# A change to a kernel

A Trainium2 kernel in Tile. Each change is traced through the code before it is run; then its result is given, and at the end why.

## The inputs

From the reference program:

~~~python
D_MODEL = 1024
BATCH = 1
SEQ = 1024
DEPTH = 2
HEAD_DIM = 64
SB_HEADS = 8
SB_WIDTH = SB_HEADS * HEAD_DIM
NSA_HEADS = 8
NSA_KV_HEADS = 2
NSA_GROUP = NSA_HEADS // NSA_KV_HEADS
NSA_WIDTH = NSA_HEADS * HEAD_DIM
NSA_KV_WIDTH = NSA_KV_HEADS * HEAD_DIM
CMP_LEN = 32
CMP_STRIDE = 16
CMP_HIDDEN = 128
SLC_BLOCK = 64
SLC_TOPK = 8
WINDOW = 256
Q_BLOCK = 128
ROPE_THETA = 10000.0
EPS = 1e-6
NEG = -1e30
FORCE = 1e4
IN_SIZES = (SB_WIDTH, SB_WIDTH, SB_WIDTH, SB_WIDTH,
            NSA_WIDTH, NSA_KV_WIDTH, NSA_KV_WIDTH, NSA_KV_WIDTH, NSA_KV_WIDTH, NSA_KV_WIDTH, NSA_KV_WIDTH,
            NSA_WIDTH, 3 * NSA_HEADS, D_MODEL, D_MODEL)
N_IN = sum(IN_SIZES)
kernel_name = "hybrid_stickbreaking_nsa_adaln"
_drawn_inputs = setup_inputs
def setup_inputs(seed: int = 0) -> dict:
    key = jax.random.key(seed)
    ks = jax.random.split(key, 24)
    L, D, d = DEPTH, D_MODEL, HEAD_DIM
    nrm = lambda k, shape, s: jax.random.normal(k, shape, jnp.float32) * s
    return {
        "x": nrm(ks[0], (BATCH, SEQ, D), 1.0),
        "c": nrm(ks[1], (BATCH, D), 1.0),
        "ada_w": nrm(ks[2], (L, D, 3 * D), 0.5 * D ** -0.5),
        "ada_b": nrm(ks[3], (L, 3 * D), 0.01),
        "norm_g": 1.0 + nrm(ks[4], (L, D), 0.02),
        "w_in": nrm(ks[5], (L, D, N_IN), D ** -0.5),
        "q_norm_g": 1.0 + nrm(ks[6], (L, d), 0.02),
        "kc_norm_g": 1.0 + nrm(ks[7], (L, d), 0.02),
        "ks_norm_g": 1.0 + nrm(ks[8], (L, d), 0.02),
        "kw_norm_g": 1.0 + nrm(ks[9], (L, d), 0.02),
        "cmp_pe_k": nrm(ks[10], (L, CMP_LEN, d), 0.1),
        "cmp_w1_k": nrm(ks[11], (L, CMP_LEN * d, CMP_HIDDEN), (CMP_LEN * d) ** -0.5),
        "cmp_w2_k": nrm(ks[12], (L, CMP_HIDDEN, d), CMP_HIDDEN ** -0.5),
        "cmp_pe_v": nrm(ks[13], (L, CMP_LEN, d), 0.1),
        "cmp_w1_v": nrm(ks[14], (L, CMP_LEN * d, CMP_HIDDEN), (CMP_LEN * d) ** -0.5),
        "cmp_w2_v": nrm(ks[15], (L, CMP_HIDDEN, d), CMP_HIDDEN ** -0.5),
        "w_proj_a": nrm(ks[16], (L, SB_WIDTH, D), SB_WIDTH ** -0.5),
        "w_proj_b": nrm(ks[17], (L, NSA_WIDTH, D), NSA_WIDTH ** -0.5),
        "w_out": nrm(ks[18], (L, D, D), D ** -0.5),
    }
def setup_inputs(seed=0):
    import zlib
    import numpy as np
    out = dict(_drawn_inputs(seed))
    spreads = {}
    factors = {'ada_b': 8.0,
     'norm_g': 8.0,
     'q_norm_g': 8.0,
     'kc_norm_g': 8.0,
     'ks_norm_g': 8.0,
     'kw_norm_g': 8.0,
     'cmp_pe_k': 8.0,
     'cmp_w1_k': 5.159,
     'cmp_w2_k': 4.986,
     'cmp_pe_v': 8.0}
    for name, (base, spread) in spreads.items():
        noise = np.random.default_rng([zlib.crc32(name.encode()), seed]).standard_normal(out[name].shape)
        drawn = base * np.exp(spread * noise) if base else spread * noise
        out[name] = __import__('jax').numpy.asarray(drawn.astype(out[name].dtype))
    for name, factor in factors.items():
        out[name] = (out[name] * factor).astype(out[name].dtype)
    return out
~~~

## The kernel

This version passes the check below. Parts that the changes do not touch are left out, as marked.

~~~python
import numpy as np
import concourse.bass as bass
from concourse import mybir
F32 = mybir.dt.float32
F32R = mybir.dt.float32r
BF16 = mybir.dt.bfloat16
I32 = mybir.dt.int32
AF = mybir.ActivationFunctionType
ALU = mybir.AluOpType
AX = mybir.AxisListType
PSUM = bass.MemoryType.PSUM
DRAM = bass.MemoryType.DRAM
P = 128
S = 1024
D = 1024
KD = D // P
NT = S // P
HD = 64
NEG = -1e30
EPS = 1e-6
N_IN = 5912
SBQ, SBK, SBV, SBZ = 0, 512, 1024, 1536
NQ, KC, VC, KS, VS, KW, VW = 2048, 2560, 2688, 2816, 2944, 3072, 3200
NZ, NG, MA, MB = 3328, 3840, 3864, 4888
CONST_COLS = {}
def make_consts():
    parts = []
    def put(name, a):
        a = np.asarray(a, np.float32).reshape(P, -1)
        start = sum(x.shape[1] for x in parts)
        CONST_COLS[name] = (start, start + a.shape[1])
        parts.append(a)
# ... lines 33 to 52 left out
    half = HD // 2
    freq = (10000.0 ** (-np.arange(half, dtype=np.float64) / half)).astype(np.float32)
    def table(pos):
        ang = (pos.astype(np.float32)[..., None] * freq).astype(np.float32).astype(np.float64)
        return np.cos(ang).astype(np.float32), np.sin(ang).astype(np.float32)
# ... lines 58 to 65 left out
CONSTS = make_consts()
NCONST = CONSTS.shape[1]
class Trunk:
    def __init__(self, tc, I, O, depth=2, dbg=None):
        self.tc, self.nc, self.I, self.O, self.depth = tc, tc.nc, I, O, depth
        self.dbg = dbg or {}
        self.n = 0
        self.fill = []
        self.debt = 0.0
        self.clock, self.seq, self.later = 0.0, 0, []
        self.plan, self.at, self.loaded = [], 0, {}
        self.tail = 0.1
        self.nsa_ratio = 1.05
        self.sb_ratio = 1.5
    def tl(self, pool, shape, dt, tag, **k):
        self.n += 1
        return pool.tile(list(shape), dt, tag=tag, name=f"{tag}_{self.n}", **k)
    def cst(self, name):
        a, b = CONST_COLS[name]
        return self.consts[:, a - P:b - P]
    def load_consts(self):
        nc = self.nc
        nc.sync.dma_start(self.consts, self.I["consts"][:, P:])
        nc.vector.tensor_copy(self.identb, self.ident)
        nc.vector.tensor_copy(self.mask["m_strict"], self.cst("m_strict"))
        nc.vector.tensor_copy(self.mask["m_causal"], self.cst("b_win")[:, 256:384])
    def split(self, src, hi, lo):
        nc = self.nc
        nc.scalar.copy(hi, src)
        nc.vector.tensor_tensor(lo, src, hi.bitcast(F32), ALU.subtract)
# ... lines 96 to 129 left out
    def split_raw(self, raw):
        n = raw.shape[2]
        w = self.tl(self.wpool, [P, 2, 2, 280], F32R, "w", bufs=6)
        self.split(raw, w[:, 0, :, :n], w[:, 1, :, :n])
        return w
    def load_group(self, srcs, ncols):
        return [self.split_raw(raw) for raw in self.load_raw(srcs, ncols)]
    def mm3_gen(self, ps, pairs, cost):
        nc = self.nc
        n = len(pairs)
        for x, ((lh, ll), (rh, rl)) in enumerate(pairs):
            nc.tensor.matmul(ps, lh, rh, start=(x == 0), stop=False)
            yield cost
            nc.tensor.matmul(ps, lh, rl, start=False, stop=False)
            yield cost
            nc.tensor.matmul(ps, ll, rh, start=False, stop=(x == n - 1))
            yield cost
    def t_pairs(self, w, u, half, act, ks=range(KD)):
        hi, lo = act[half]
        return [((w[k // 2][:, 0, k % 2, u * P:u * P + P], w[k // 2][:, 1, k % 2, u * P:u * P + P]),
                 (hi[:, k, :], lo[:, k, :])) for k in ks]
    def n_pairs(self, w, t, act, ncols):
        hi, lo = act[t // 4]
        sl = slice(t % 4 * P, t % 4 * P + P)
        return [((hi[:, k, sl], lo[:, k, sl]),
                 (w[k // 2][:, 0, k % 2, :ncols], w[k // 2][:, 1, k % 2, :ncols])) for k in range(KD)]
    def t_unit(self, w, u, half, act, ks=range(KD)):
        ps = self.tl(self.pproj, [P, 512], F32, "proj", bufs=2)
        self.run_gen(self.mm3_gen(ps, self.t_pairs(w, u, half, act, ks), 0.213))
        return ps
    def n_unit(self, w, t, act, ncols):
        ps = self.tl(self.pproj, [P, 512], F32, "proj", bufs=2)[:, :ncols]
        self.run_gen(self.mm3_gen(ps, self.n_pairs(w, t, act, ncols), 0.000417 * ncols))
        return ps
    def tick(self, us):
        self.clock += us
        while self.later and self.later[0][0] <= self.clock:
            self.later.pop(0)[2]()
    def defer(self, us, f):
        self.seq += 1
        self.later.append((self.clock + us, self.seq, f))
        self.later.sort(key=lambda x: x[:2])
    def flush(self):
        while self.later:
            self.clock = max(self.clock, self.later[0][0])
            self.later.pop(0)[2]()
    def run_gen(self, gen):
        for c in gen:
            self.tick(c)
    def prefetch(self, n=1):
        for x in range(self.at, self.at + n):
            if x < len(self.plan) and x not in self.loaded:
                self.loaded[x] = self.plan[x]()
    def take(self, ahead=1):
        self.prefetch(1 + ahead)
        self.at += 1
        return self.loaded.pop(self.at - 1)
    def pump(self, us):
        self.debt += us
        while self.debt > 0 and self.fill:
            try:
                c = next(self.fill[0][1])
                self.debt -= c
                self.tick(c)
            except StopIteration:
                self.fill.pop(0)
        if not self.fill:
            self.debt = 0.0
    def drain_fill(self, kind=None):
        while any(kind in (None, k) for k, _ in self.fill):
            self.run_gen(self.fill.pop(0)[1])
        self.debt = 0.0
    def run_jobs(self, jobs, ratio):
        for n in range(len(jobs) + 1):
            B = jobs[n - 1][1] if n else []
            A = jobs[n][0] if n < len(jobs) else []
            us = (jobs[n - 1][2] if n else 2.0) * ratio
            merged = []
            for x in range(max(len(A), len(B))):
                merged += A[x:x + 1] + B[x:x + 1]
            for f in merged:
                f()
                self.pump(us * (1 - self.tail) / len(merged))
            self.pump(us * self.tail)
    def run(self):
        tc, nc, I = self.tc, self.nc, self.I
        with tc.tile_pool(name="const", bufs=1) as cp, \
                tc.tile_pool(name="big", bufs=1) as self.big, \
                tc.tile_pool(name="wpool", bufs=1) as self.wpool, \
                tc.tile_pool(name="stage", bufs=2) as self.stage, \
                tc.tile_pool(name="lay", bufs=1) as self.lay, \
                tc.tile_pool(name="dram", bufs=1, space=DRAM) as self.dram, \
                tc.tile_pool(name="pproj", bufs=1, space=PSUM) as self.pproj, \
                tc.tile_pool(name="psc", bufs=1, space=PSUM) as self.psc, \
                tc.tile_pool(name="ptr", bufs=1, space=PSUM) as self.ptr, \
                tc.tile_pool(name="pav", bufs=1, space=PSUM) as self.pav:
            self.consts = self.tl(cp, [P, NCONST - P], F32, "consts")
            self.ident = self.tl(cp, [P, P], F32, "ident")
            nc.sync.dma_start(self.ident, I["consts"][:, 0:P])
            self.ones = self.tl(cp, [P, P], F32, "ones")
            nc.vector.memset(self.ones, 1.0)
# ... lines 231 to 242 left out
    def silu_c(self, pool):
        nc = self.nc
        c = self.tl(pool, [P, KD], F32, "c")
        nc.sync.dma_start(c, self.I["c"].rearrange("o (k p) -> p (o k)", p=P))
        sg = self.tl(pool, [P, KD], F32, "csg")
        nc.scalar.activation(sg, c, AF.Sigmoid)
        nc.vector.tensor_tensor(sg, sg, c, ALU.mult)
        return sg
    def mod_part(self, pool, l, part, sc, tag, steps):
        nc = self.nc
        acc = self.tl(pool, [P, D], F32, tag, bufs=1)
        def step(k):
            a = self.tl(pool, [P, D], F32, "ada", bufs=2)
            nc.sync.dma_start(a, self.I["ada_w"][l, k * P:(k + 1) * P, part * D:(part + 1) * D])
            if k == 0:
                nc.vector.tensor_scalar(acc, a, sc[:, 0:1], None, ALU.mult)
            else:
                nc.vector.scalar_tensor_tensor(acc, a, sc[:, k:k + 1], acc, ALU.mult, ALU.add)
# ... lines 261 to 263 left out
    def mod_cols(self, acc, pool=None, tag="proj", bufs=2, k0=0, k1=KD):
        ps = self.tl(pool or self.pproj, [P, 512], F32, tag, bufs=bufs)
        for k in range(k0, k1):
            self.nc.tensor.matmul(ps[:, k:k + 1], acc[:, k * P:(k + 1) * P], self.ones[:, 0:1], start=True, stop=True)
        return ps[:, 0:KD]
    def mod_ab(self, l, pool, steps):
        nc, I = self.nc, self.I
        sc = self.silu_c(pool)
        B = self.tl(self.lay, [P, KD], F32, "Bcol", bufs=2)
        A = self.tl(self.lay, [P, KD], F32, "Acol", bufs=2)
        ab = self.tl(pool, [P, 2, KD], F32, "adab")
        gn = self.tl(pool, [P, KD], F32, "gn")
        nc.sync.dma_start(ab, I["ada_b"][l, 0:2 * D].rearrange("(s k p) -> p s k", p=P, s=2))
        nc.sync.dma_start(gn, I["norm_g"][l].rearrange("(k p) -> p k", p=P))
        self.mods[l] = (A, B)
        def fin(part, ps):
            if part == 1:
                nc.vector.scalar_tensor_tensor(A, ps, 1.0, ab[:, 1], ALU.add, ALU.add)
                nc.vector.tensor_tensor(A, A, gn, ALU.mult)
            else:
                nc.vector.tensor_tensor(B, ps, ab[:, 0], ALU.add)
        acc = [self.mod_part(pool, l, part, sc, f"acc{part}", steps) for part in (1, 0)]
        def cols():
            for part, x in zip((1, 0), acc):
                fin(part, self.mod_cols(x))
        return cols
    def mod_gate(self, l, pool, steps):
        nc, I = self.nc, self.I
        sc = self.silu_c(pool)
        gate = self.tl(self.lay, [P, D], F32, "gate")
        nc.sync.dma_start(gate, I["ada_b"][l, 2 * D:3 * D].partition_broadcast(P))
        acc = self.mod_part(pool, l, 2, sc, "acc2", steps)
        def rows():
            for h in range(2):
                ps = self.tl(self.pproj, [P, 512], F32, "proj", bufs=2)
                nc.tensor.matmul(ps, self.ones, acc[:, h * 512:(h + 1) * 512], start=True, stop=True)
                nc.vector.tensor_tensor(gate[:, h * 512:(h + 1) * 512], ps, gate[:, h * 512:(h + 1) * 512], ALU.add)
        return gate, rows
    def act_half(self, half):
        return (self.tl(self.big, [P, KD, 512], F32R, f"acthi{half}"),
                self.tl(self.big, [P, KD, 512], F32R, f"actlo{half}"))
    def norm_rows(self, pool, xs, tag, on_pool=False):
        nc = self.nc
        n = len(xs)
        ss = self.tl(pool, [P, n], F32, tag + "ss")
        for t, x in enumerate(xs):
            junk = self.tl(pool, [P, D], BF16, "junk")
            nc.scalar.activation(junk, x, AF.Square, accum_out=ss[:, t:t + 1])
        r = self.rsqrt(pool, ss, n, 1.0 / D, tag, on_pool)
        for t, x in enumerate(xs):
            nc.vector.tensor_scalar(x, x, r[:, t:t + 1], None, ALU.mult)
    def norm_t(self, xs, k):
        ps = self.tl(self.ptr, [P, 512], F32, "tr", bufs=2)
        for t in range(4):
            self.nc.tensor.transpose(ps[:, t * P:(t + 1) * P], xs[t][:, k * P:(k + 1) * P], self.ident)
        return ps
    def modulate(self, pool, src, a, b, hi, lo, bufs=2, on_scalar=False):
        nc = self.nc
        h = self.tl(pool, [P, 512], F32, "h32", bufs=bufs)
        if on_scalar:
            nc.scalar.activation(h, src, AF.Identity, scale=a, bias=b)
            nc.scalar.copy(hi, h)
        else:
            nc.vector.tensor_scalar(h, src, a, b, ALU.mult, ALU.add)
            nc.scalar.activation(hi, src, AF.Identity, scale=a, bias=b)
        return lambda: nc.vector.tensor_tensor(lo, h, hi.bitcast(F32), ALU.subtract)
    def norm_first(self):
        tc, nc, I = self.tc, self.nc, self.I
        rope = self.open_rope(0)
        with tc.tile_pool(name="norm0", bufs=1, reuse_waits="tile") as pool:
            A = self.tl(self.lay, [P, KD], F32, "Acol", bufs=2)
            B = self.tl(self.lay, [P, KD], F32, "Bcol", bufs=2)
            ab = self.tl(pool, [P, 2, KD], F32, "adab")
            gn = self.tl(pool, [P, KD], F32, "gn")
            ada = {}
            acc = [self.tl(pool, [P, D], F32, f"acc{part}") for part in range(2)]
            def load_x(half):
                xs = []
                for t in range(4):
                    x = self.tl(pool, [P, D], F32, "x", bufs=4)
                    nc.sync.dma_start(x, I["x"][(half * 4 + t) * P:(half * 4 + t + 1) * P, :])
                    xs.append(x)
                return xs
            def load_ada(part):
                for k in range(KD):
                    a = self.tl(pool, [P, D], F32, "ada", bufs=4)
                    nc.sync.dma_start(a, I["ada_w"][0, k * P:(k + 1) * P, part * D:part * D + D])
                    ada[part, k] = a
            def add(part, k0, k1):
                for k in range(k0, k1):
                    if k == 0:
                        nc.vector.tensor_scalar(acc[part], ada[part, k], sc[:, 0:1], None, ALU.mult)
                    else:
                        nc.vector.scalar_tensor_tensor(acc[part], ada[part, k], sc[:, k:k + 1], acc[part],
                                                       ALU.mult, ALU.add)
            def square(half, t, on_scalar=True):
                junk = self.tl(pool, [P, D], BF16, "junk")
                s = ss[half][:, t:t + 1]
                if on_scalar:
                    nc.scalar.activation(junk, xs[half][t], AF.Square, accum_out=s)
                else:
                    nc.vector.tensor_tensor_reduce(junk, xs[half][t], xs[half][t], 1.0, 0.0, ALU.mult, ALU.add, s)
            def mm(half, k):
                hi, lo = act[half]
                for u in range(2):
                    for x, (l, r) in enumerate(((0, hi), (0, lo), (1, hi))):
                        nc.tensor.matmul(ps[half][u], w[k // 2][:, l, k % 2, u * P:u * P + P], r[:, k],
                                         start=(k == 0 and x == 0), stop=(k == KD - 1 and x == 2))
            def chunks(half, src, between):
                hi, lo = act[half]
# ... lines 374 to 384 left out
            sc = self.silu_c(pool)
            nc.sync.dma_start(ab, I["ada_b"][0, 0:2 * D].rearrange("(s k p) -> p s k", p=P, s=2))
            nc.sync.dma_start(gn, I["norm_g"][0].rearrange("(k p) -> p k", p=P))
            xs = [load_x(0)]
            ss = [self.tl(pool, [P, 4], F32, f"ss{h}") for h in range(2)]
# ... lines 390 to 404 left out
            nc.vector.scalar_tensor_tensor(A, p1, 1.0, ab[:, 1], ALU.add, ALU.add)
            nc.vector.tensor_tensor(A, A, gn, ALU.mult)
            raws = list(self.plan.pop(0)())
            load_ada(0)
            add(0, 0, KD)
            w = [self.split_raw(x) for x in raws[:2]]
            for h in range(0, KD, 4):
                pb = self.mod_cols(acc[0], self.pav if h else self.psc, "av" if h else "sc", 1 if h else 3, h, h + 4)
                nc.vector.tensor_tensor(B[:, h:h + 4], pb[:, h:h + 4], ab[:, 0, h:h + 4], ALU.add)
            w += [self.split_raw(x) for x in raws[2:]]
            xs.append(load_x(1))
            nr = {}
            def newton():
                nr[1] = self.rsqrt(pool, ss[1], 4, 1.0 / D, "nr1")
            def scale(t):
                if t % 2:
                    nc.scalar.mul(xs[1][t], xs[1][t], nr[1][:, t:t + 1])
                else:
                    nc.vector.tensor_scalar(xs[1][t], xs[1][t], nr[1][:, t:t + 1], None, ALU.mult)
            chunks(0, lambda k: raw0[:, k], {
                0: [lambda: square(1, 0)], 1: [lambda: square(1, 1, False)], 2: [lambda: square(1, 2)],
                3: [lambda: square(1, 3, False), newton], 6: [lambda: scale(0), lambda: scale(1)],
                7: [lambda: scale(2), lambda: scale(3)]})
            chunks(1, lambda k: self.norm_t(xs[1], k), {})
            self.load_consts()
            rope()
        self.mods[0] = (A, B)
        self.first = ps
        return act
    def norm_half(self, l, pool, x4, half):
        nc = self.nc
        A, B = self.mods[l]
        xs = [x4[:, t] for t in range(4)]
        self.norm_rows(pool, xs, "nr")
        hi, lo = self.act_half(half)
        def chunk(k):
            self.modulate(pool, self.norm_t(xs, k), A[:, k:k + 1], B[:, k:k + 1], hi[:, k], lo[:, k])()
        for k in range(KD):
            self.defer(6.0 + 1.0 * k, lambda k=k: chunk(k))
        return hi, lo
    def rope_table(self, pool, l, names, cos, sin, nt, tag):
        nc = self.nc
        kinds = len(names)
        g = self.tl(pool, [P, kinds, HD], F32, tag + "g")
        for x, (nm, scale) in enumerate(names):
            nc.sync.dma_start(g[:, x], self.I[nm][l].partition_broadcast(P))
            if scale != 1.0:
                nc.gpsimd.tensor_scalar(g[:, x], g[:, x], scale, None, ALU.mult)
        rt = self.tl(pool, [P, 2, nt, kinds, HD], F32, tag + "t")
        cos = cos.rearrange("p (t d) -> p t d", d=32)
        sin = sin.rearrange("p (t d) -> p t d", d=32)
        gn = self.tl(pool, [P, 2, HD], F32, "gn")[:, :kinds]
        nc.gpsimd.tensor_scalar(gn, g, -1.0, None, ALU.mult)
        for x in range(kinds):
            g1 = g[:, x:x + 1, 0:32].to_broadcast([P, nt, 32])
            g2 = g[:, x:x + 1, 32:64].to_broadcast([P, nt, 32])
            n2 = gn[:, x:x + 1, 32:64].to_broadcast([P, nt, 32])
            nc.gpsimd.tensor_tensor(rt[:, 0, :, x, 0:32], cos, g1, ALU.mult)
            nc.gpsimd.tensor_tensor(rt[:, 0, :, x, 32:64], cos, g2, ALU.mult)
            nc.gpsimd.tensor_tensor(rt[:, 1, :, x, 0:32], sin, n2, ALU.mult)
            nc.gpsimd.tensor_tensor(rt[:, 1, :, x, 32:64], sin, g1, ALU.mult)
        return rt
    def open_rope(self, l):
        self.rope_pool = self.tc.tile_pool(name=f"rope{l}", bufs=1, reuse_waits="tile")
        pool = self.rope_pool.__enter__()
        def tables():
            rk = self.rope_table(pool, l, (("ks_norm_g", 1.0), ("kw_norm_g", 1.0)),
                                 self.cst("cos"), self.cst("sin"), NT, "rk")
            rq = self.rope_table(pool, l, (("q_norm_g", HD ** -0.5),), self.cst("cos"), self.cst("sin"), NT, "rq")
            rc = self.rope_table(pool, l, (("kc_norm_g", 1.0),), self.cst("cos_c"), self.cst("sin_c"), 1, "rc")
            self.rope = (rk, rq, rc)
        return tables
    def rope_raw(self, pool, ps, rt, t, kinds, ss, tag, bufs):
        nc = self.nc
        nh = ps.shape[1] // HD
        per = nh // kinds
        x = self.tl(pool, [P, nh, HD], F32, tag + "x", bufs=2)
        nc.scalar.copy(x, ps.rearrange("p (h d) -> p h d", d=HD))
        t1 = self.tl(pool, [P, nh, HD], F32, tag + "t1", bufs=2)
        nc.scalar.activation(t1, x, AF.Square)
        nc.vector.tensor_reduce(ss, t1, AX.X, ALU.add)
        t2 = self.tl(pool, [P, nh, HD], F32, tag + "t2", bufs=bufs)
        for kd in range(kinds):
            h = slice(kd * per, (kd + 1) * per)
            A = rt[:, 0, t, kd:kd + 1].to_broadcast([P, per, HD])
            nc.vector.tensor_tensor(t2[:, h], x[:, h], A, ALU.mult)
            for o in range(2):
                B = rt[:, 1, t, kd:kd + 1, o * 32:o * 32 + 32].to_broadcast([P, per, 32])
                nc.vector.tensor_tensor(t1[:, h, o * 32:o * 32 + 32], x[:, h, 32 - o * 32:64 - o * 32], B, ALU.mult)
        nc.vector.tensor_tensor(t2, t2, t1, ALU.add)
        return t2
    def pair(self):
        return self.tl(self.stage, [P, 2, 512], F32R, "s2")
    def compress_in(self, ps, half, xs):
        st = self.pair().rearrange("p l (r m) -> p l r m", r=2)
        self.split(ps.rearrange("p (m r) -> p r m", r=2), st[:, 0], st[:, 1])
        for g in range(2):
            for r in range(2):
                self.nc.gpsimd.dma_start(xs[r * 64:r * 64 + 64, :, g, half * 256:half * 256 + 256],
                                         st[g * 64:g * 64 + 64, :, r, :].bitcast(F32))
    def w1_group(self, l, kv):
        nc = self.nc
        w1 = self.I["cmp_w1_" + kv][l].rearrange("(j p) h -> p j h", p=P)
        ws = []
        for a in range(4):
            raw = self.tl(self.wpool, [P, 2, 280], F32, "raw", bufs=4)
            rv = raw[:, :, 0:256].rearrange("p k (a b) -> p k a b", b=P)
            for kk in range(2):
                nc.sync.dma_start(rv[:, kk], w1[:, a * 4 + kk * 2:a * 4 + kk * 2 + 2, :])
            w = self.tl(self.wpool, [P, 2, 2, 280], F32R, "w", bufs=6)
            self.split(raw[:, :, :256], w[:, 0, :, :256], w[:, 1, :, :256])
            ws.append(w)
        return ws
    def compress(self, pool, l, kv, xs, then):
        nc, I = self.nc, self.I
        pe = self.tl(pool, [16, P], F32, "pe")
        nc.sync.dma_start(pe, I["cmp_pe_" + kv][l].rearrange("(j r) d -> j (r d)", r=2))
        w2 = self.tl(pool, [P, HD], F32, "w2")
        nc.sync.dma_start(w2, I["cmp_w2_" + kv][l])
        pt = self.tl(self.ptr, [P, 512], F32, "tr", bufs=2)
        nc.tensor.transpose(pt[:, 0:16], pe, self.ident[0:16, 0:16])
# ... lines 526 to 543 left out
            def out():
                po = self.tl(self.pav, [P, 512], F32, "av", bufs=1)[:, 0:64]
                nc.tensor.matmul(po, u, w2, start=True, stop=True)
                then(po)
            self.defer(4.0, out)
        return hidden
    def early(self, l, act):
        tc, nc, I = self.tc, self.nc, self.I
        win = I["w_in"][l].rearrange("(k p) n -> p k n", p=P)
        QK = self.QK
        with tc.tile_pool(name=f"early{l}", bufs=1, reuse_waits="tile") as pool:
            rtk, rtq, rtc = self.rope
            nc.gpsimd.memset(self.VCS.bitcast(F32), 0.0)
            w = None if self.first else self.take()
            xs = []
            for u in range(2):
                x = self.tl(pool, [P, 2, 3, 520], F32R, "xs", bufs=2)
                nc.gpsimd.memset(x[:, :, 0:2, 512:520].bitcast(F32), 0.0)
                nc.gpsimd.memset(x[:, :, 2, :].bitcast(F32), 0.0)
                xs.append(x)
            for half in range(2):
                for u in range(2):
                    ps = self.first[half][u] if self.first else self.t_unit(w, u, half, act)
                    self.compress_in(ps, half, xs[u])
            def qk_unit(w, kinds, rt, row0):
                for th in range(2):
                    ss = self.tl(pool, [P, 16], F32, "rpss", bufs=2)
                    raw = []
                    for x in range(4):
                        t = th * 4 + x
                        ps = self.n_unit(w, t, act, 256)
                        raw.append(self.rope_raw(pool, ps, rt, t, kinds, ss[:, x * 4:x * 4 + 4], "rp", 6))
                    r = self.rsqrt(pool, ss, 16, 1.0 / HD, "rp")
                    for x in range(4):
                        nc.vector.tensor_tensor(raw[x], raw[x],
                                                r[:, x * 4:x * 4 + 4].unsqueeze(2).to_broadcast([P, 4, HD]), ALU.mult)
                    def store(raw=raw, th=th):
                        for tp in range(2):
# ... lines 582 to 590 left out
                            for a in range(2):
                                r = row0 + a * P
                                nc.sync.dma_start(QK[:, r:r + P, c:c + 256].rearrange("l p t -> p l t"),
                                                  st[:, :, a * 256:a * 256 + 256].bitcast(F32))
                    self.defer(6.0, store)
            self.first = None
            qk_unit(self.take(), 2, rtk, 1536)
            def got_k(pk):
                R = self.tl(pool, [P, 2, HD], F32, "Rc")
                ss = self.tl(pool, [P, 1], F32, "rcss")
                raw = self.rope_raw(pool, pk, rtc, 0, 1, ss, "rc", 1)
                r = self.rsqrt(pool, ss, 1, 1.0 / HD, "rc")
                for x in range(2):
                    nc.vector.tensor_scalar(R[:, x], raw[:, 0], r, None, ALU.mult)
                def store():
                    pt = self.tl(self.ptr, [P, 512], F32, "tr", bufs=2)
                    nc.tensor.transpose(pt[:, 0:P], R.rearrange("p a b -> p (a b)"), self.ident)
                    self.split(pt[:, 0:P], self.KCS[:, 0], self.KCS[:, 1])
                self.defer(6.0, store)
            def got_v(pv):
                vv = self.tl(pool, [P, 2, HD], F32R, "vv")
                self.split(pv, vv[:, 0], vv[:, 1])
                for g in range(2):
                    for par in range(2):
                        nc.gpsimd.dma_start(self.VCS[par * 64:par * 64 + 64, g, par, :],
                                            vv[g * 64:g * 64 + 64].bitcast(F32).rearrange("p a b -> p (a b)"))
            hid_k = self.compress(pool, l, "k", xs[0], got_k)
# ... lines 618 to 627 left out
            for z in range(4):
# ... lines 629 to 634 left out
                for u in range(2):
                    for half in range(2):
# ... lines 637 to 643 left out
                        del steps[:2]
                        r0 = z * 256 + u * 128
                        nc.sync.dma_start(self.SZ[r0:r0 + P, half * 512:half * 512 + 512], s)
            self.flush()
            gate_rows()
# ... lines 649 to 651 left out
    def store_v(self, ps, t, h0):
        nc = self.nc
        vt = self.pair()[:, 0].rearrange("p (h c) -> p h c", c=P)
        src = ps[:, 0:256].rearrange("p (h d) -> p h d", d=HD)
        self.split(src, vt[:, :, 0:64], vt[:, :, 64:128])
        nc.sync.dma_start(self.VD[t * P:(t + 1) * P, h0:h0 + 4, :], vt.bitcast(F32))
    def load_stack_k(self, pool, row, tag="kk"):
        nc = self.nc
        k = self.tl(pool, [P, 2, S], F32R, tag)
        src = self.QK[:, row:row + 64, :].rearrange("l d t -> d l t")
        nc.gpsimd.dma_start(k[0:64], src)
        nc.gpsimd.dma_start(k[64:128], src)
        return k
    def load_v(self, pool, h):
        v = self.tl(pool, [P, NT, P], F32R, "V")
        self.nc.gpsimd.dma_start(v, self.VD[:, h, :].rearrange("(t p) c -> p t c", p=P))
        return v
    def scores(self, q, k, c0, c1, masks):
        nc = self.nc
        n = c1 - c0
        ps = self.tl(self.psc, [P, 512], F32, "sc", bufs=3)[:, :n]
        nc.tensor.matmul(ps, q, k[:, 0, c0:c1], start=True, stop=False)
        nc.tensor.matmul(ps, q, k[:, 1, c0:c1], start=False, stop=not masks)
        for x, (c, m) in enumerate(masks):
            nc.tensor.matmul(ps[:, c - c0:c - c0 + P], self.identb, self.mask[m],
                             start=False, stop=(x == len(masks) - 1))
        return ps
    def transposed(self, pool, blocks):
# ... lines 680 to 688 left out
        for x in live:
            if runs and runs[-1][1] == x:
                runs[-1][1] = x + 1
            else:
# ... lines 693 to 695 left out
        return hi, lo
    def av(self, ps, items, first, last):
        nc = self.nc
        n = len(items)
        for x, (lhsT, hi, lo, (a, b), (c, d)) in enumerate(items):
            nc.tensor.matmul(ps[:, c:d], lhsT, hi[:, a:b], start=(first and x == 0), stop=False, skip_group_check=True)
            nc.tensor.matmul(ps[:, c:d], lhsT, lo[:, a:b], start=False, stop=(last and x == n - 1),
                             skip_group_check=True)
    def finish_pair(self, pool, o, row, m, gate_row):
        nc = self.nc
        sz = self.tl(pool, [P, 256], F32, "szl", bufs=1)
        nc.sync.dma_start(sz, self.SZ[gate_row:gate_row + P, m * 256:m * 256 + 256])
        nc.vector.tensor_tensor(o, o, sz, ALU.mult)
        nc.sync.dma_start(self.AD[row:row + P, m * 256:m * 256 + 256], o)
    def merge(self, pool, ps, o, par):
        nc = self.nc
        a = par * 64
        b = 64 - a
        t = self.tl(pool, [P, 256], F32, "mt", bufs=1)
        nc.scalar.copy(t[a:a + 64], ps[b:b + 64, 0:256])
        nc.vector.tensor_tensor(o[a:a + 64], ps[a:a + 64, 0:256], t[a:a + 64], ALU.add)
    def nsa(self, l):
        tc, nc = self.tc, self.nc
        with tc.tile_pool(name=f"nsa{l}", bufs=2, reuse_waits="tile") as pool:
            kv, qs, cmp = {}, {}, {}
            def load_kv(g):
                if g < 2:
                    kv[g] = (self.load_stack_k(pool, 1536 + g * 64), self.load_stack_k(pool, 1664 + g * 64),
                             self.load_v(pool, 8 + g), self.load_v(pool, 10 + g))
            def load_q(n):
                if n >= 8:
                    return
                g, m = n // 4, n % 4
                q = self.tl(pool, [P, 4, 256], F32R, "q")
                for hl in range(2):
                    nc.gpsimd.dma_start(
                        q[hl * 64:hl * 64 + 64],
                        self.QK[hl, 1024 + g * 256:1024 + g * 256 + 256, m * 256:m * 256 + 256]
                        .rearrange("(h d) t -> d h t", d=64))
                qs[n] = q
            def cmp_job(n):
                g, m = n // 4, n % 4
                st = {"sel": [None, None], "pg": [None, None]}
                cmp[n] = st
                return ([lambda x=x: self.nsa_cmp(pool, g, m, x, qs[n], st) for x in range(2)],
                        [lambda: self.nsa_cmp_t(pool, st)], 1.5)
            def head_job(n, h, st):
                g, m = n // 4, n % 4
                hs = {}
                A, B = [], []
                if h == 0:
                    A.append(lambda: load_q(n + 1))
                if m == 3 and h == 3:
                    A.append(lambda: load_kv(g + 1))
                for x in range(2):
# ... lines 751 to 753 left out
                def fin():
                    if h % 2 == 0:
                        st["o"] = self.tl(pool, [P, 256], F32, "o")
                    self.merge(pool, hs["ps"], st["o"], h % 2)
                    if h % 2 == 1:
                        hd = g * 4 + h - 1
                        self.finish_pair(pool, st["o"], 512 + hd * 64, m, hd * 64)
# ... lines 761 to 807 left out
    def nsa_cmp_t(self, pool, st):
        pt = self.tl(self.ptr, [P, 512], F32, "tr", bufs=2)
        for x in range(2):
            for hp in range(2):
                self.nc.tensor.transpose(pt[:, hp * 256 + x * P:hp * 256 + x * P + P],
                                         st["pg"][x][:, hp * 2:hp * 2 + 2].rearrange("p a b -> p (a b)"), self.ident)
        st["ch"] = self.tl(pool, [P, 512], F32R, "ch")
        st["cl"] = self.tl(pool, [P, 512], F32R, "cl")
        self.split(pt, st["ch"], st["cl"])
    def nsa_select(self, pool, i, p, nn):
        nc = self.nc
        im = self.tl(pool, [P, 72], F32, "im", bufs=1)
        nc.gpsimd.memset(im, 0.0)
        nc.vector.tensor_reduce(im[:, 1:1 + nn], p.rearrange("p h n -> p n h"), AX.X, ALU.add)
        b = self.tl(pool, [P, 16], F32, "ib")
# ... lines 823 to 840 left out
        def begin():
            hs["e", x] = self.tl(pool, [P, S], F32, "E", bufs=4)
            hs["w", x] = self.tl(pool, [P, 384], F32, "ew", bufs=4)
            hs["mx", x] = self.tl(pool, [P, 3], F32, "mx", bufs=4)
            if x == 0:
                hs["rs"] = self.tl(pool, [P, 2, 2], F32, "rs")
            return q()[:, h, x * P:x * P + P]
        def row():
            qt = begin()
            ps = self.scores(qt, kv()[0], 0, nk, [])
            nc.vector.tensor_tensor_reduce(hs["e", x][:, 0:nk], ps, self.cst("b_row")[:, 512 - nk:512], 1.0, -3e38,
                                           ALU.add, ALU.max, hs["mx", x][:, 1:2])
        def half(c):
            qt = begin() if c == 0 else q()[:, h, x * P:x * P + P]
            c1 = min(nk, c * 512 + 512)
            b = c1 - c * 512
            mx = hs["mx", x]
            ps = self.scores(qt, kv()[0], c * 512, c1, [(i * P, "m_causal")] if c == 1 else [])
            bias = cm["sel"][x][:, c * 8:c * 8 + b // 64].unsqueeze(2).to_broadcast([P, b // 64, 64])
            nc.vector.tensor_tensor_reduce(
                hs["e", x][:, c * 512:c1].rearrange("p (a b) -> p a b", b=64),
                ps.rearrange("p (a b) -> p a b", b=64), bias, 1.0,
                -3e38 if c == 0 else mx[:, 0:1], ALU.add, ALU.max, mx[:, c:c + 1])
        def win():
            e, ew, mx, rs = hs["e", x], hs["w", x], hs["mx", x], hs["rs"]
            ps = self.scores(q()[:, h, x * P:x * P + P], kv()[1], k0, nk, [])
            nc.vector.tensor_tensor_reduce(ew[:, 0:n], ps, self.cst("b_win")[:, 384 - n:384], 1.0, -3e38,
                                           ALU.add, ALU.max, mx[:, 2:3])
            nc.vector.tensor_scalar(mx[:, 1:3], mx[:, 1:3], -1.0, None, ALU.mult)
            nc.scalar.activation(e[:, 0:nk], e[:, 0:nk], AF.Exp, bias=mx[:, 1:2], accum_out=rs[:, 0, x:x + 1])
            nc.scalar.activation(ew[:, 0:n], ew[:, 0:n], AF.Exp, bias=mx[:, 2:3], accum_out=rs[:, 1, x:x + 1])
# ... lines 872 to 889 left out
        def wb(kt, x):
            i = 2 * m + x
            k0 = max(0, i - 2)
            return hs["w", x][:, (kt - k0) * P:(kt - k0) * P + P]
# ... lines 894 to 918 left out
    def pipeline(self, pool, stages, ps, first):
        tr = {}
        n = len(stages)
        def t(a):
            tr[a] = self.transposed(pool, stages[a][0]())
        def c(a):
            hi, lo = tr.pop(a)
            self.av(ps(), [(v, hi, lo, r, o) for v, r, o in stages[a][1]()], first and a == 0, a == n - 1)
        out = []
        for a in range(n + 1):
# ... lines 929 to 933 left out
    def sb(self, l):
        tc, nc = self.tc, self.nc
        with tc.tile_pool(name=f"sb{l}", bufs=2, reuse_waits="tile") as pool:
            qkv = {}
            def load(head):
                if head >= 8:
                    return
                k = self.load_stack_k(pool, 512 + head * 64)
                v = self.load_v(pool, head)
                q = self.tl(pool, [P, S], F32R, "q")
                for hl in range(2):
                    nc.gpsimd.dma_start(q[hl * 64:hl * 64 + 64], self.QK[hl, head * 64:head * 64 + 64, :])
                qkv[head] = (q, k, v)
            def job(head, m, st):
                hs = {}
                A, B = [], []
                for x in range(2):
                    A += self.sb_scores(pool, m, x, lambda: qkv[head], hs)
                def begin():
                    if m == 0:
                        load(head + 1)
                    hs["ps"] = self.tl(self.pav, [P, 512], F32, "av", bufs=1)
# ... lines 956 to 959 left out
                def fin():
                    if head % 2 == 0:
                        st[m] = self.tl(pool, [P, 256], F32, f"o{m}", bufs=1)
                    self.merge(pool, hs["ps"], st[m], head % 2)
                    if head % 2 == 1:
                        self.finish_pair(pool, st[m], head // 2 * 128, m, 512 + head // 2 * 128)
# ... lines 966 to 974 left out
    def sb_scores(self, pool, m, x, qkv, hs):
# ... lines 976 to 978 left out
        def chunk(c0):
            q, k, _ = qkv()
            if c0 == 0:
                hs["e", x] = self.tl(pool, [P, S], F32, "E", bufs=4)
                hs["c", x] = self.tl(pool, [P, S + 8], F32, "C", bufs=3)
                nc.gpsimd.memset(hs["c", x][:, nk:nk + 1], 1.0)
            e, c = hs["e", x], hs["c", x]
            c1 = min(nk, c0 + 512)
            ps = self.scores(q[:, i * P:i * P + P], k, c0, c1, [(i * P, "m_strict")] if c1 == nk else [])
            nc.scalar.activation(c[:, c0:c1], ps, AF.Sigmoid, scale=-(HD ** -0.5))
            nc.scalar.activation(e[:, c0:c1], ps, AF.Sigmoid, scale=HD ** -0.5)
            if c1 == nk:
                rev = c[:, nk - 1::-1]
# ... lines 992 to 994 left out
    def queue_projections(self, l, act):
        nc = self.nc
        def t_group(what, r0):
            w = self.take()
            for u in range(2):
                for half in range(2):
                    ps = self.tl(self.pproj, [P, 512], F32, "proj", bufs=2)
                    yield from self.mm3_gen(ps, self.t_pairs(w, u, half, act), 0.213)
                    r = slice(r0 + u * P, r0 + u * P + P)
                    c = slice(half * 512, half * 512 + 512)
                    if what == "qk":
                        s = self.pair()
                        self.split(ps, s[:, 0], s[:, 1])
                        nc.sync.dma_start(self.QK[:, r, c].rearrange("l p t -> p l t"), s.bitcast(F32))
                    else:
                        s = self.tl(self.stage, [P, 512], F32, "sz")
                        nc.scalar.copy(s, ps)
                        nc.sync.dma_start(self.MD[r, c], s)
        def v_group(h0):
            w = self.take()
            for t in range(NT):
                ps = self.tl(self.pproj, [P, 512], F32, "proj", bufs=2)[:, 0:256]
                yield from self.mm3_gen(ps, self.n_pairs(w, t, act, 256), 0.107)
                self.store_v(ps, t, h0)
# ... lines 1019 to 1022 left out
    def plan_layer(self, l):
        I = self.I
        win = I["w_in"][l].rearrange("(k p) n -> p k n", p=P)
        def cols(c0):
            return lambda: self.load_group(lambda kc: [(win[:, kc:kc + 2, c0:c0 + 256], 0, 256, 0)], 256)
        def raw(c0):
            return lambda: self.load_raw(lambda kc: [(win[:, kc:kc + 2, c0:c0 + 256], 0, 256, 0)], 256)
        def kv(c0, gates):
            def f(kc):
                r = [(win[:, kc:kc + 2, c0:c0 + 512].rearrange("p k (s c) -> p k s c", c=256)[:, :, :, 0:128],
                      0, 256, 128)]
                if gates:
                    r.append((win[:, kc:kc + 2, NG:NG + 24], 256, 280, 0))
                return r
            return lambda: self.load_group(f, 280 if gates else 256)
        pa = I["w_proj_a"][l].rearrange("(k p) n -> p k n", p=P)
        pb = I["w_proj_b"][l].rearrange("(k p) n -> p k n", p=P)
        wo = I["w_out"][l].rearrange("(k p) n -> p k n", p=P)
        def proj(c0):
            return lambda: self.load_group(
                lambda kc: [((pa if kc < 4 else pb)[:, kc % 4:kc % 4 + 2, c0:c0 + 256], 0, 256, 0)], 256)
        def outp(c0):
            return lambda: self.load_group(lambda kc: [(wo[:, kc:kc + 2, c0:c0 + 256], 0, 256, 0)], 256)
        p = [raw(KC) if l == 0 else cols(KC), kv(KS, False), kv(VS, True), lambda: self.w1_group(l, "k"), cols(NQ),
             lambda: self.w1_group(l, "v"), cols(NQ + 256)]
        p += [cols(c) for c in (NZ, NZ + 256, SBZ, SBZ + 256)]
        for a in range(2):
            p += [cols(SBK + a * 256), cols(SBQ + a * 256), cols(SBV + a * 256)]
        p += [cols(MA + a * 256) for a in range(8)]
        for _ in range(1 if l == self.depth - 1 else 2):
            p += [proj(c * 256) for c in range(4)] + [outp(c * 256) for c in range(4)]
        self.plan += p
    def output(self, l, xsrc, dst):
        tc, nc, I = self.tc, self.nc, self.I
        last = l == self.depth - 1
        ab = [self.act_half(half) for half in range(2)]
        def load(half):
            hi, lo = ab[half]
            for k0, k1 in ((4, 8), (0, 3), (3, 4)):
                nc.gpsimd.dma_start(lo[:, k0:k1, :].bitcast(F32), self.AD[k0 * P:k1 * P, half * 512:half * 512 + 512]
                                    .rearrange("(k p) t -> p k t", p=P))
                for k in range(k0, k1):
                    self.split(lo[:, k].bitcast(F32), hi[:, k], lo[:, k])
        load(0)
        nxt = []
        rope = None if last else self.open_rope(l + 1)
        with tc.tile_pool(name=f"out{l}", bufs=1, reuse_waits="tile") as pool:
            if rope:
                rope()
            for halves in ([(0, 1)] if last else [(0,), (1,)]):
                y = {h: (self.tl(pool, [P, KD, 512], F32R, f"yh{h if last else 0}"),
                         self.tl(pool, [P, KD, 512], F32R, f"yl{h if last else 0}")) for h in halves}
                for u2 in range(4):
                    c0 = u2 * 256
                    w = self.take()
                    for u in range(2):
                        for half in halves:
                            self.y_unit(pool, w, u, half, ab, c0 + u * P, y[half], u2 * 2 + u)
                            if u2 == 0 and u == 0 and half == 0:
                                with tc.issue_after(self.gt.ins):
                                    load(1)
                x4 = None if last else self.tl(pool, [P, 4, D], F32, "x4")
                for c in range(4):
                    c0 = c * 256
                    w = self.take()
                    for half in halves:
                        for t4 in range(4):
                            t = half * 4 + t4
                            xr = self.tl(pool, [P, 256], F32, "xr", bufs=2)
                            nc.sync.dma_start(xr, xsrc[t * P:(t + 1) * P, c0:c0 + 256])
                            ps = self.n_unit(w, t4, [y[half]], 256)
                            r = self.tl(pool, [P, 256], F32, "res", bufs=2)
                            nc.vector.tensor_tensor(r, ps, self.gate[:, c0:c0 + 256], ALU.mult)
                            o = r if last else x4[:, t4, c0:c0 + 256]
                            nc.vector.tensor_tensor(o, r, xr, ALU.add)
                            nc.sync.dma_start(dst[t * P:(t + 1) * P, c0:c0 + 256], o)
                if not last:
                    nxt.append(self.norm_half(l + 1, pool, x4, halves[0]))
            self.flush()
        return nxt
    def y_unit(self, pool, w, u, half, ab, r0, y, ku):
        nc = self.nc
        t = []
        for x, ks in ((1, range(4, 8)), (0, range(0, 4))):
            gt = self.tl(pool, [P, 512], F32, "gt", bufs=4)
            self.gt = nc.gpsimd.dma_start(gt, self.MD[x * D + r0:x * D + r0 + P, half * 512:half * 512 + 512])
            nc.scalar.activation(gt, gt, AF.Sigmoid)
            ps = self.t_unit(w, u, half, ab, ks)
            nc.vector.tensor_tensor(gt, ps, gt, ALU.mult)
            t.append(gt)
        nc.vector.tensor_tensor(t[0], t[0], t[1], ALU.add)
        self.split(t[0], y[0][:, ku], y[1][:, ku])
    def layer(self, l, act, xsrc, dst):
        self.QK = self.tl(self.dram, [2, 1792, S], F32, f"QK{l}")
        self.VD = self.tl(self.dram, [S, 12, P], F32, f"VD{l}")
        self.SZ = self.tl(self.dram, [1024, S], F32, f"SZ{l}")
        self.MD = self.tl(self.dram, [2048, S], F32, f"MD{l}")
        self.AD = self.tl(self.dram, [1024, S], F32, f"AD{l}")
        self.G = self.tl(self.lay, [P, NT, 24], F32, "G")
        self.KCS = self.tl(self.lay, [P, 2, P], F32R, "KCS")
        self.VCS = self.tl(self.lay, [P, 2, 2, P], F32R, "VCS")
        self.early(l, act)
        self.queue_projections(l, act)
        self.nsa(l)
        self.drain_fill("sb")
        self.sb(l)
        self.drain_fill()
        return self.output(l, xsrc, dst)
_INS = ["x", "c", "ada_w", "ada_b", "norm_g", "w_in", "q_norm_g", "kc_norm_g", "ks_norm_g", "kw_norm_g",
        "cmp_pe_k", "cmp_w1_k", "cmp_w2_k", "cmp_pe_v", "cmp_w1_v", "cmp_w2_v", "w_proj_a", "w_proj_b", "w_out"]
def build(nc, arrays):
    import concourse.tile as tile
    aps = {k: nc.dram_tensor(f"in_{k}", a.shape, mybir.dt.from_np(a.dtype), kind="ExternalInput").ap()
           for k, a in arrays.items()}
    out = nc.dram_tensor("out_0", (S, D), F32, kind="ExternalOutput").ap()
    with tile.TileContext(nc) as tc:
        Trunk(tc, aps, {"out": out}, depth=arrays["w_in"].shape[0]).run()
def kernel(**inputs):
    import concourse.bacc as bacc
    from concourse.bass_utils import run_bass_kernel_spmd
    nc = bacc.Bacc("TRN2", target_bir_lowering=False, num_devices=1)
    arrays = {k: np.ascontiguousarray(inputs[k]) for k in _INS}
    arrays["x"] = arrays["x"].reshape(S, D)
    arrays["consts"] = CONSTS
    build(nc, arrays)
    r = run_bass_kernel_spmd(nc, [{f"in_{k}": a for k, a in arrays.items()}], core_ids=[0])
    return r.results[0]["out_0"].reshape(1, S, D)
~~~

## The check

Each version is built for the chip and then run in the instruction-level simulator with its race detector on. The run must end, and the outputs must be finite and agree with the reference within bounds. A version can fail by a data race, a semaphore race, a deadlock, NaN or inf, wrong values, a read of memory that it has not written, or a refusal by the build. The simulator fills memory that was never written with NaN and refuses most reads of bytes that still belong to an earlier tile. Tile gives a tile its slot at its first write; tiles of one tag take their slots in the order in which the code first writes them, while other ready work may be reordered; a deadlock over slots is found when the kernel is built. The race detector takes semaphore waits and drains, with what follows from them, as order. Queue order serves between TensorE's matmuls and transposes, except in the row-tile case below; on another engine it does not order a compute instruction's write after an earlier compute instruction's read, whatever the distance. It also counts as data races, when nothing orders them, two engines on one PSUM bank and 32-partition quadrant, reads included; two matmuls from different row tiles of one tiling mode into one bank and quadrant; and two Pool instructions in which different Q7 cores both read or both write the same 16 partitions, the cores being counted from each operand's start partition. A wait on an engine's compute instruction covers its earlier compute instructions. Most reads of SBUF or PSUM bytes last written under another tensor's name are refused, padding included.

## Change 1, to the kernel above

~~~diff
--- before.py
+++ after.py
@@ -449,20 +449,20 @@
         for x, (nm, scale) in enumerate(names):
             nc.sync.dma_start(g[:, x], self.I[nm][l].partition_broadcast(P))
             if scale != 1.0:
-                nc.gpsimd.tensor_scalar(g[:, x], g[:, x], scale, None, ALU.mult)
+                nc.vector.tensor_scalar(g[:, x], g[:, x], scale, None, ALU.mult)
         rt = self.tl(pool, [P, 2, nt, kinds, HD], F32, tag + "t")
         cos = cos.rearrange("p (t d) -> p t d", d=32)
         sin = sin.rearrange("p (t d) -> p t d", d=32)
         gn = self.tl(pool, [P, 2, HD], F32, "gn")[:, :kinds]
-        nc.gpsimd.tensor_scalar(gn, g, -1.0, None, ALU.mult)
+        nc.vector.tensor_scalar(gn, g, -1.0, None, ALU.mult)
         for x in range(kinds):
             g1 = g[:, x:x + 1, 0:32].to_broadcast([P, nt, 32])
             g2 = g[:, x:x + 1, 32:64].to_broadcast([P, nt, 32])
             n2 = gn[:, x:x + 1, 32:64].to_broadcast([P, nt, 32])
-            nc.gpsimd.tensor_tensor(rt[:, 0, :, x, 0:32], cos, g1, ALU.mult)
-            nc.gpsimd.tensor_tensor(rt[:, 0, :, x, 32:64], cos, g2, ALU.mult)
-            nc.gpsimd.tensor_tensor(rt[:, 1, :, x, 0:32], sin, n2, ALU.mult)
-            nc.gpsimd.tensor_tensor(rt[:, 1, :, x, 32:64], sin, g1, ALU.mult)
+            nc.vector.tensor_tensor(rt[:, 0, :, x, 0:32], cos, g1, ALU.mult)
+            nc.vector.tensor_tensor(rt[:, 0, :, x, 32:64], cos, g2, ALU.mult)
+            nc.vector.tensor_tensor(rt[:, 1, :, x, 0:32], sin, n2, ALU.mult)
+            nc.vector.tensor_tensor(rt[:, 1, :, x, 32:64], sin, g1, ALU.mult)
         return rt
     def open_rope(self, l):
         self.rope_pool = self.tc.tile_pool(name=f"rope{l}", bufs=1, reuse_waits="tile")
@@ -1078,7 +1078,7 @@
                     for u in range(2):
                         for half in halves:
                             self.y_unit(pool, w, u, half, ab, c0 + u * P, y[half], u2 * 2 + u)
-                            if u2 == 0 and u == 0 and half == 0:
+                            if u2 == 0 and half == 0 and u == (0 if last else 1):
                                 with tc.issue_after(self.gt.ins):
                                     load(1)
                 x4 = None if last else self.tl(pool, [P, 4, D], F32, "x4")
@@ -1105,7 +1105,7 @@
         t = []
         for x, ks in ((1, range(4, 8)), (0, range(0, 4))):
             gt = self.tl(pool, [P, 512], F32, "gt", bufs=4)
-            self.gt = nc.gpsimd.dma_start(gt, self.MD[x * D + r0:x * D + r0 + P, half * 512:half * 512 + 512])
+            self.gt = (nc.gpsimd if ku < 2 else nc.sync).dma_start(gt, self.MD[x * D + r0:x * D + r0 + P, half * 512:half * 512 + 512])
             nc.scalar.activation(gt, gt, AF.Sigmoid)
             ps = self.t_unit(w, u, half, ab, ks)
             nc.vector.tensor_tensor(gt, ps, gt, ALU.mult)
~~~

### Trace

1. The diff, in order.
 (a) `rope_table`: the q scale, the negation into `gn` and the four products into `rt` move from `nc.gpsimd` to `nc.vector`. Touched: SBUF tags `gn`, `rkg/rqg/rcg`, `rkt/rqt/rct`, and the `cos`/`sin` constants. Shapes and indices are unchanged.
 (b) `output`: the condition that calls `load(1)` becomes `u == (0 if last else 1)`. Touched: `acthi1`, `actlo1`, DRAM `AD`, and the anchor `self.gt.ins`.
 (c) `y_unit`: the `gt` load is on the Pool queue for `ku < 2` and on `nc.sync` otherwise. Touched: tag `gt` (4 slots) and DRAM `MD`.
 No PSUM tag, pool size or tile shape changes.

2. (a) Are the operands legal on VectorE? `nc.vector.tensor_scalar(gn, g, -1.0, None, ALU.mult)` has one SBUF input. The products take `cos` as [128, nt, 32] and `g1` broadcast to [128, nt, 32], into `rt[:, 0, :, x, 0:32]`, also [128, nt, 32]. With nt=8, kinds is 2 (rk) or 1 (rq); with nt=1 (rc), kinds is 1. All are F32 in SBUF. `rope_raw` puts the same kind of broadcast operand on VectorE. The Trainium skill's VectorE page warns of a hang when two SBUF inputs start in different quadrants; here `cos`, `g` and `gn` all start at partition 0, so no instruction is of that kind. The in-place `g[:, x]` scale has identical input and output patterns, which is not the partial overlap that goes wrong in a 2-port mode.

3. (a) Who writes the inputs first? In `norm_first`, `self.load_consts()` is traced before `rope()`, so the `consts` DMA precedes the `cos` reads. `g` is filled by the sync DMA for each x before the negation. `gn` for rq and rc is `[:, :kinds]` with kinds=1, so only block 0 is written, and `gn[:, x:x+1, 32:64]` with x=0 reads only block 0. In `rt`, halves 0:32 and 32:64 of both planes are written for each x, so every element read by `rope_raw` is written. Values: 0.125 and -1 scale exactly, and the products are the same F32 products.

4. (a) `gn` is one tag in a `bufs=1` pool, written by rk, then rq, then rc. Can rq's VectorE write overtake rk's VectorE reads of `gn` without order? Queue order alone would not serve. The release of rk's tile depends on all its accessors, and Tile makes the next tile's first write wait for it. The reads of rk's `gn` depend on its `g` DMA and `sin`, not on rq, so that wait has no cycle. For layer 1, `rope()` runs inside `output(0)`; its memory may have belonged to earlier pools, and the pool carries `reuse_waits="tile"`, under which each tile still waits for the earlier accesses that Tile sees to its own bytes, whatever the writing engine. The closing of the earlier rope pool is on left-out lines and is not touched.

5. (a) Neighbours. On Pool, the moved instructions leave the `memset`s and DMAs; their semaphore waits were generated per access, so no hand-written wait is lost. On VectorE they sit before `y_unit`'s multiplies and need only DMA data. No PSUM is involved, so no bank meets a new engine.

6. (b) Is `load(1)` called exactly once, before `ab[1]` is read?
 Layer 0 (not last): halves are (0,), then (1,). Trip u2=0, u=0, half=0: 0 == 1 is false. Trip u2=0, u=1, half=0: true, one call. Trips u2=1..3: false. In the second pass half is 1, so never. The first read of `ab[1]` is in that second pass.
 Layer 1 (last): halves are (0,1). Trip u=0, half=0: true, one call; the next trip, u=0, half=1, reads `ab[1]` just after. At u=1, half=0: 1 == 0 is false. So one call each time, ahead of the reader.

7. (b) Is the anchor on the right engine? At layer 0, ku = 0*2+1 = 1; at layer 1, ku = 0. Both are below 2, so `self.gt` is a Pool-queue DMA, and the edge binds `load(1)`'s `nc.gpsimd.dma_start` calls as before. The splits are on ScalarE and VectorE and get no edge. Can the edge form a cycle? The anchor at layer 0 fills the fourth `gt` tile, at layer 1 the second; four slots exist, so neither needs a slot released by work behind `load(1)`, and neither reads `ab[1]`. It needs `MD`, written during the projections that `drain_fill()` finished tracing. No cycle.

8. (b) Slot order for `acthi1`/`actlo1`: layer 0's `act` tile, then `ab[1]`, then `norm_half(1, ...)`'s tile for half 1. The last is written only in deferred chunks after the second pass, later than `load(1)` in either placement. Order is unchanged.

9. (c) Is the sync DMA legal and ordered? `gt` and `MD` are both F32, so there is no cast and HWDGE may carry it; 128 partitions by 512 contiguous elements is few descriptors. `MD` is written by `nc.sync.dma_start(self.MD[r, c], s)` and now read from the same queue. The Trainium skill's DMA page says the same queue does not order a read after an earlier DMA's write; a completion wait is required. `MD` is a tile of the DRAM pool, so Tile records the write-read dependency on the DMA's completion and emits it. `SZ` follows the same path, written and read on sync.

10. (c) Does the mixture of queues break `gt` slot reuse? Tile 5 waits for the release of an earlier `gt` tile, whose accessors include the sigmoid, the multiply and the `t[0]` add. For non-last layers ku=2's first load on sync is tile 5, and the release wait is by semaphore, so the changing issuer is covered.

11. (c) Can the sync queue lock up, a `gt` load stuck behind a weight load that itself needs that `gt`? `take()` at u2 traces the raw loads of group u2+1 before u2's `gt` loads. Raw has 4 slots and a group takes 4. Raw 3 of group u2+1 needs the split of raw 3 of group u2, which needs a `w` slot (6 slots, 4 per group) freed by group u2-1's matmuls. Those need PSUM `proj` slots freed through the `gt` of u2-1, traced and issued earlier. So the chain points backward: u2+1 raws never need u2's `gt`. Splits 3 and 4 of group u2+1 do wait on u2's matmuls, but they are ScalarE/VectorE work with no sync DMA behind them that u2 needs. `load_raw` is left out; the conclusion holds if its DMAs are on sync, and more easily if elsewhere. The `xr` loads already share sync in an equivalent position.

12. Weighing. No fault was found. The riskiest new access is the sync-queue `gt` load of `MD` for ku ≥ 2, closed by Tile's tracked dependency on the `self.MD[r, c]` store and by the backward slot chain of step 11; next is the `load(1)` anchor, closed by `ku < 2` holding at both calls. The forecast is that the version builds without a slot cycle and gives the same values.

Verdict before the run: it passes the check (chance of passing: 92 in 100).

### Result

The version passed the check.

## Why change 1 passed

A near version read memory that it had not written, or went out of bounds:

~~~text
RuntimeError: Attempt to read data for sbuf tensor acthi1_4984_23781 (id: 3483) accessed memory that's potentially conflicting with
  - acthi1_2722_13190 (line 82, 
~~~

From that version to this one:

~~~diff
--- before.py
+++ after.py
@@ -1079,5 +1079,5 @@
                         for half in halves:
                             self.y_unit(pool, w, u, half, ab, c0 + u * P, y[half], u2 * 2 + u)
-                            if u2 == 0 and u == 1 and half == 0:
+                            if u2 == 0 and half == 0 and u == (0 if last else 1):
                                 with tc.issue_after(self.gt.ins):
                                     load(1)
~~~

The weak place is the call site of `load(1)`, the only writer of `ab[1]` in `output`. It must come before the first `y_unit` with half 1. The layers differ: `for halves in ([(0, 1)] if last else [(0,), (1,)])`. At layer 0 half 1 is a second pass, so calling at u=1 of u2=0 is early enough. At layer 1 the order is u=0 half 0, u=0 half 1, u=1 half 0. `u == (0 if last else 1)` calls after the first of these, so the second reads loaded data.

The near version's `u == 1` calls after the third. The second trip's `t_unit` then takes `hi[:, k, :]` from an `acthi1` tile nobody has written, whose slot still holds an earlier `acthi1`. The message says this: a read of `acthi1_4984_23781` conflicts with `acthi1_2722_13190`. The message names no layer, but layer 0 evaluates both conditions alike and this version passes, so the read is layer 1's, of `ab[1]`. The deciding rule, from the code's order and the message, is that a tile must be written before the code reads it.

The anchor stays on Pool in both layers, since ku is 1 or 0 and `ku < 2` holds.

On a chip. No chip run of this version is shown, and a pass in the simulator leaves that open.

The trace in hindsight. The forecast was right. Step 6 decided it: it ran both layers and found one `load(1)` call ahead of the reader, including layer 1's "next trip, u=0, half=1", the very read on which the near version stops.

Recounted: anchors at the fourth `gt` tile in layer 0 and the second in layer 1; tile 5 first on sync in layer 0; six `w` slots at four per group, so the third and fourth splits of the next group wait on the current one.

Step 8 stops at the tiles made up to the end of `output(0)` and omits layer 1's `ab[1]`, the tile in the message. Step 11 rests partly on the left-out `load_raw`. The result settles steps 7 and 11 for this build: no slot cycle; and steps 9 and 10 for the race detector.

To carry over. When the one call that fills a buffer is moved inside nested loops whose order differs by layer, list the trips of each layer and check that the call precedes the first trip that reads the buffer.
